# A change to a kernel

A Trainium2 kernel in Tile for eight cores. Each change is traced through the code before it is run; then its result is given, and at the end why.

## The inputs

From the reference program:

~~~python
D_MODEL = 1024
BATCH = 1
SEQ = 1024
DEPTH = 1
D_BRANCH = D_MODEL
N_BRANCH = 3
CONV_K = 31
HGRN_HEAD = 128
HGRN_HEADS = D_BRANCH // HGRN_HEAD
HGRN_CHUNK = 64
FOX_HEAD = 64
FOX_HEADS = D_BRANCH // FOX_HEAD
Q_BLOCK = 128
EPS = 1e-6
SPLIT_SIZES = (D_BRANCH, D_BRANCH, D_BRANCH,
               D_BRANCH, D_BRANCH, D_BRANCH, D_BRANCH,
               D_BRANCH, D_BRANCH, D_BRANCH, D_BRANCH, FOX_HEADS,
               N_BRANCH * D_MODEL)
N_IN = sum(SPLIT_SIZES)
kernel_name = 'hybrid_conv_hgrn2_fox_gated'
_drawn_inputs = setup_float32
def setup_float32(seed: int = 0) -> dict:
    key = jax.random.key(0)
    ks = jax.random.split(key, 15)
    nrm = jax.random.normal
    return {
        'x': nrm(ks[0], (BATCH, SEQ, D_MODEL), jnp.float32),
        'norm_g': 1.0 + 0.02 * nrm(ks[1], (DEPTH, D_MODEL), jnp.float32),
        'w_in': nrm(ks[2], (DEPTH, D_MODEL, N_IN), jnp.float32) * D_MODEL ** -0.5,
        'conv_w': nrm(ks[3], (DEPTH, CONV_K, D_BRANCH), jnp.float32) * CONV_K ** -0.5,
        'conv_b': 0.02 * nrm(ks[4], (DEPTH, D_BRANCH), jnp.float32),
        'conv_ln_g': 1.0 + 0.02 * nrm(ks[5], (DEPTH, D_BRANCH), jnp.float32),
        'conv_ln_b': 0.02 * nrm(ks[6], (DEPTH, D_BRANCH), jnp.float32),
        'hgrn_lb_logits': 0.5 * nrm(ks[7], (DEPTH, D_BRANCH), jnp.float32),
        'hgrn_norm_g': 1.0 + 0.02 * nrm(ks[8], (DEPTH, D_BRANCH), jnp.float32),
        'fox_f_bias': 2.0 + 0.1 * nrm(ks[9], (DEPTH, FOX_HEADS), jnp.float32),
        'fox_qn_g': 1.0 + 0.02 * nrm(ks[10], (DEPTH, FOX_HEAD), jnp.float32),
        'fox_kn_g': 1.0 + 0.02 * nrm(ks[11], (DEPTH, FOX_HEAD), jnp.float32),
        'w_branch': nrm(ks[12], (DEPTH, N_BRANCH, D_BRANCH, D_MODEL), jnp.float32) * D_BRANCH ** -0.5,
        'w_out': nrm(ks[13], (DEPTH, D_MODEL, D_MODEL), jnp.float32) * (0.5 * D_MODEL ** -0.5),
    }
def setup_float32(seed=0):
    import zlib
    import numpy as np
    out = dict(_drawn_inputs(seed))
    spreads = {}
    factors = {'norm_g': 8.0,
     'conv_b': 32.439,
     'conv_ln_g': 48.739,
     'conv_ln_b': 48.325,
     'hgrn_norm_g': 37.629,
     'fox_f_bias': 8.0,
     'fox_qn_g': 8.0,
     'fox_kn_g': 8.0}
    for name, (base, spread) in spreads.items():
        noise = np.random.default_rng([zlib.crc32(name.encode()), seed]).standard_normal(out[name].shape)
        drawn = base * np.exp(spread * noise) if base else spread * noise
        out[name] = __import__('jax').numpy.asarray(drawn.astype(out[name].dtype))
    for name, factor in factors.items():
        out[name] = (out[name] * factor).astype(out[name].dtype)
    return out
def setup_inputs():
    return {k: jnp.asarray(v).astype(jnp.bfloat16) for k, v in setup_float32(0).items()}
~~~

## The kernel

This version passes the check below. Parts that the changes do not touch are left out, as marked.

~~~python
import concourse.bass as bass
from concourse import mybir
from concourse.replica_groups import CoreAddress, get_dma_mask_from_physical, logical_to_physical_core_id
dt = mybir.dt
AF = mybir.ActivationFunctionType
ALU = mybir.AluOpType
AX = mybir.AxisListType
ET = mybir.EngineType
GROUP = [list(range(8))]
B16 = dt.bfloat16
F32 = dt.float32
ALL = ("core_a", "core_b", "hbm")
OFF = dict(a_val=0, a_glu=1024, a_gate=2048, b_q=3072, b_f=4096, b_i=5120, b_gate=6144,
           c_q=7168, c_k=8192, c_v=9216, c_gate=10240, c_f=11264, merge=11280)
def input_shard_spec():
    return {
        "x": (None, ALL, None),
        "conv_w": (None, None, ALL),
        "conv_b": (None, ALL),
        "conv_ln_g": (None, ALL),
        "conv_ln_b": (None, ALL),
        "hgrn_norm_g": (None, ALL),
        "fox_f_bias": (None, ALL),
    }
def kernel(tc, ins, outs):
    nc = tc.nc
    with tc.sbuf_pool(name="cst", bufs=1) as cst, \
            tc.sbuf_pool(name="wk", bufs=2) as wkp, tc.psum_pool(name="ps", bufs=1) as ps:
        pid = nc.sync.partition_id()
        with tc.manual_schedule(engines={ET.PE, ET.SP, ET.Pool}):
            body(tc, nc, ins, outs, pid, cst, wkp, ps)
def body(tc, nc, ins, outs, pid, cst, wkp, ps):
    V, S, G, PE, SY = nc.vector, nc.scalar, nc.gpsimd, nc.tensor, nc.sync
# ... lines 34 to 36 left out
    def mm():
        return ps.tile([128, 512], F32, name="mm", tag="mm", bufs=6)
    def tt():
        return ps.tile([128, 8, 128], B16, name="tt", tag="tt", bufs=2)
    KS = [0, 2, 5, 8]
    def kj(k):
        j = 0 if k < 2 else 1 if k < 5 else 2
        return j, k - KS[j]
    last_dve, last_pe, last_act = [None], [None], [None]
    TAGS = dict(yp="w_b_f", yct="w_b_q", ysq="w_c_q", zz="w_b_gate", ya="w_a_glu", A="w_a_val", yb="w_a_gate", yc="w_c_gate",
                KT="w_c_k", Sb="thg", yaT="uph", ybT="k1", mixT="FP", mix="f", gth="W", on="PL2", wo0="hT0", wo1="hT1", wo2="hT2", ycT0="q0", ycT1="Qs", xA="w_b_f", oqA="w_b_q", oqB="w_c_q", zer="Sf0", junk="sga", h="sgb", E2="E")
    for n in ("wm0", "wm1", "wm2", "wb0", "wb1", "wb2", "full"):
        TAGS[n] = "big"
    def sb(shape, d, name):
        tag = TAGS.get(name, name)
        return cst.tile(shape, d, name=name, tag=tag, bufs=4 if tag == "big" else 1)
    def w4(name, shape=(128, 512)):
        return wkp.tile(list(shape), F32, name=name, tag="w4", bufs=4)
    def w2(name, shape=(128, 512)):
        return wkp.tile(list(shape), B16, name=name, tag="w2", bufs=5)
    xown = sb([128, 1024], B16, "xown")
# ... lines 58 to 61 left out
    G.affine_select(out=idm[:], in_=ones[:], pattern=[[-1, 128]], compare_op=ALU.is_equal, fill=0.0, base=0, channel_multiplier=1)
    sel = sb([128, 36], B16, "sel")
    for q in range(4):
        G.affine_select(out=sel[32 * q:32 * q + 32], in_=ones[32 * q:32 * q + 32, 0:36], pattern=[[1, 36]], compare_op=ALU.is_equal, fill=0.0, base=-30 - q, channel_multiplier=1)
# ... lines 66 to 71 left out
    S.dma_start(out=vecs[0:8], in_=ins["norm_g"].rearrange("a (k d) -> (a k) d", k=8))
    wts = {}
    def load_w(n):
        t = sb([128, 8, 128], B16, "w_" + n)
        SY.dma_start(out=t[:], in_=wk[:, :, bass.ds(pid * 128 + OFF[n], 128)])
        wts[n] = t
# ... lines 78 to 99 left out
    with tc.collective(replica_groups=GROUP, shared_outs=[t[:] for t in hT], sems=3) as cc:
# ... lines 101 to 103 left out
        V.scalar_tensor_tensor(out=junk[:, 640:1024], in0=xown[:, 640:1024], scalar=1.0 / 1024, in1=xown[:, 640:1024], op0=ALU.mult, op1=ALU.mult, accum_out=ss[:, 3:4])
        V.scalar_tensor_tensor(out=ss[:, 1:2], in0=ss[:, 0:1], scalar=1e-6, in1=ss[:, 3:4], op0=ALU.add, op1=ALU.add)
        G.tensor_tensor(out=ss[:, 2:3], in0=ss[:, 1:2], in1=mhalf[:, 0:1], op=ALU.pow)
        mE = sb([128, 64], dt.int16, "mE")
        G.affine_select(out=mE[:], in_=i64[:], pattern=[[-2, 64]], compare_op=ALU.is_equal, fill=0.0, base=0, channel_multiplier=1)
        mO = sb([128, 64], dt.int16, "mO")
        G.affine_select(out=mO[:], in_=i64[:], pattern=[[-2, 64]], compare_op=ALU.is_ge, fill=0.0, base=0, channel_multiplier=1)
        G.affine_select(out=mO[:], in_=mO[:], pattern=[[2, 64]], compare_op=ALU.is_ge, fill=0.0, base=1, channel_multiplier=-1)
        masks = {}
        def mk_mask(H):
            nb = 64 // H
            m = sb([128, 64], dt.int16, "msk%d" % H)
            mv = m[:].rearrange("p (n h) -> p n h", h=H)
            G.affine_select(out=mv, in_=i64[:].rearrange("p (n h) -> p n h", h=H), pattern=[[-2 * H, nb], [0, H]], compare_op=ALU.is_ge, fill=0.0, base=0, channel_multiplier=1)
            G.affine_select(out=mv, in_=mv, pattern=[[2 * H, nb], [0, H]], compare_op=ALU.is_ge, fill=0.0, base=H - 1, channel_multiplier=-1)
            masks[H] = m
        mk_mask(2)
        h = sb([128, 1024], B16, "h")
        V.tensor_scalar(out=h[:], in0=xown[:], scalar1=ss[:, 2:3], scalar2=None, op0=ALU.mult)
        pw = mm()
        def warm(n):
            for i in range(n):
                PE.matmul(pw[:, 0:128], lhsT=ones[:], rhs=ones[:], start=True, stop=True)
# ... lines 127 to 140 left out
        for j in range(3):
            cc.wait_inc(cc.sems[j], incs[j], acquire=[hT[j][:]])
    gth00 = sb([128, 4, 128], B16, "gth00")
    pw = mm()
# ... lines 145 to 159 left out
    for r, n in enumerate(("conv_ln_g", "conv_ln_b", "hgrn_norm_g")):
        SY.dma_start(out=vecs2[r:r + 1], in_=ins[n][:, :])
    for r, n in enumerate(("fox_qn_g", "fox_kn_g")):
        SY.dma_start(out=vecs2[3 + r:4 + r].rearrange("a (c d) -> a c d", c=2), in_=ins[n][:, :].unsqueeze(1).to_broadcast([1, 2, 64]))
    for q in range(4):
# ... lines 165 to 170 left out
    G.affine_select(out=trif[:], in_=onef[:], pattern=[[1, 128]], compare_op=ALU.is_ge, fill=0.0, base=0, channel_multiplier=-1)
# ... lines 172 to 175 left out
        G.affine_select(out=negm[64 * b:64 * b + 64], in_=zer[64 * b:64 * b + 64], pattern=[[-1, 192]], compare_op=ALU.is_ge, fill=-1e30, base=128 * b, channel_multiplier=1)
# ... lines 177 to 182 left out
    def hrhs(k, hf):
        j, kk = kj(k)
        return hT[j][:, 4 * hf:4 * hf + 4, kk, :]
    def proj(n, hf, ev):
        p = mm()
        for k in range(8):
            j, kk = kj(k)
            PE.matmul(p[:], lhsT=wts[n][:, k], rhs=hT[j][:, :, kk, 64 * hf:64 * hf + 64] if n == "c_q" else hrhs(k, hf), start=k == 0, stop=k == 7)
        ev(p, slice(512 * hf, 512 * hf + 512), hf)
    uph = sb([128, 4, 256], B16, "uph")
    thg = sb([128, 1024], B16, "thg")
    U = sb([128, 4, 264], B16, "U")
    V.memset(U[:, :, 0:8], 0.0)
    def ev_glu(p, sl, hf):
        S.activation(thg[:, sl], p[:], AF.Tanh, scale=0.5)
    def ev_val(p, sl, hf):
        V.scalar_tensor_tensor(out=uph[:, :, 128 * hf:128 * hf + 128].rearrange("p q u -> p u q"), in0=thg[:, sl].rearrange("p (u q) -> p u q", q=4), scalar=1.0,
                               in1=p[:].rearrange("p (u q) -> p u q", q=4), op0=ALU.add, op1=ALU.mult)
    pgv = [(n, hf, mm()) for n in ("a_glu", "a_val") for hf in range(2)]
    for j, which in ((0, "a_glu"), (0, "a_val"), (1, "a_glu"), (1, "a_val"), (2, "a_glu"), (2, "a_val")):
        for n, hf, p in pgv:
# ... lines 204 to 207 left out
            if j == 2:
                (ev_glu if n == "a_glu" else ev_val)(p, slice(512 * hf, 512 * hf + 512), hf)
    for q in range(4):
        for g in range(4):
            SY.dma_start(out=U[32 * q:32 * q + 32, g, 8:264], in_=uph[32 * g:32 * g + 32, q, :])
    wm, wb = [], []
    def load_big(name, src, after=None):
        t = sb([128, 8, 1024], B16, name)
        if after is not None:
            for k in range(0, 8, 2):
                G.tensor_copy(t[:, k, 0:1], after)
        for k in range(0, 8, 2):
            SY.dma_start(out=t[:, k:k + 2], in_=src[128 * k:128 * k + 256].rearrange("(k p) n -> p k n", p=128))
        return t
    def load_wm(b):
        wm.append(load_big("wm%d" % b, w_d[:, OFF["merge"] + 1024 * b:OFF["merge"] + 1024 * b + 1024]))
    wm.append(wm0)
    for k in range(0, 8, 4):
        SY.dma_start(out=wm0[:, k:k + 4, 512:1024], in_=wm0_src[:, k:k + 4, 512:1024])
    load_wm(1)
    load_wm(2)
    hg = sb([128, 8], F32, "hg")
    gqk = sb([128, 1], F32, "gqk")
    def consts2(ref):
        vT2_ps = tt()
        with tc.issue_after(ref.ins):
            PE.transpose(vT2_ps[:, 0, 0:8], vecs2[:], idm[0:8, 0:8])
        V.tensor_copy(vT[:, 8:16], vT2_ps[:, 0, 0:8])
        V.tensor_scalar(out=hg[:, 0:2], in0=vT[:, 8:10], scalar1=0.5, scalar2=None, op0=ALU.mult)
        V.tensor_scalar(out=hg[:, 4:6], in0=vT[:, 8:10], scalar1=0.25, scalar2=None, op0=ALU.mult)
        V.tensor_scalar(out=hg[:, 2:3], in0=vT[:, 10:11], scalar1=0.5, scalar2=None, op0=ALU.mult)
        V.tensor_tensor(out=gqk[:], in0=vT[:, 11:12], in1=vT[:, 12:13], op=ALU.mult)
        V.tensor_scalar(out=gqk[:], in0=gqk[:], scalar1=0.125, scalar2=None, op0=ALU.mult)
    f = sb([128, 1024], F32, "f")
    k1 = sb([128, 1024], B16, "k1")
    q0 = sb([128, 1024], B16, "q0")
    Qs = sb([128, 1024], B16, "Qs")
    Ks = sb([128, 1024], B16, "Ks")
    def ev_f(p, sl, hf):
        th = w4("thf")
        S.activation(th[:], p[:], AF.Tanh, scale=0.5)
        V.tensor_scalar(out=f[:, sl], in0=th[:], scalar1=0.5, scalar2=0.5, op0=ALU.mult, op1=ALU.add)
        V.tensor_scalar(out=k1[:, sl], in0=th[:], scalar1=-0.5, scalar2=0.5, op0=ALU.mult, op1=ALU.add)
    def ev_silu2(dst):
        def fn(p, sl, hf):
            th = w2("ths")
            S.activation(th[:], p[:], AF.Tanh, scale=0.5)
            V.scalar_tensor_tensor(out=dst[:, sl], in0=th[:], scalar=1.0, in1=p[:], op0=ALU.add, op1=ALU.mult)
        return fn
    i32 = sb([128, 32], B16, "i32")
    for q in range(4):
        V.tensor_copy(i32[32 * q:32 * q + 32], idm[32 * q:32 * q + 32, 32 * q:32 * q + 32])
    W = sb([128, 144, 32], B16, "W")
    Tt = sb([128, 144], B16, "Tt")
    def conv_w(gs):
      if 0 in gs:
        pT = mm()
        for g in range(4):
            PE.matmul(pT[:, 36 * g:36 * g + 36], lhsT=cwd[:, g].rearrange("p q c -> p (q c)"), rhs=sel[:], start=True, stop=True)
        V.tensor_copy(Tt[:], pT[:, 0:144])
      for g in gs:
            (G if g == 3 else V).tensor_tensor(out=W[:, 36 * g:36 * g + 36], in0=Tt[:, 36 * g:36 * g + 36].unsqueeze(2).to_broadcast([128, 36, 32]),
                                               in1=i32[:].unsqueeze(1).to_broadcast([128, 36, 32]), op=ALU.mult)
    vb = sb([128, 8, 128], B16, "vb")
    vc = sb([128, 8, 128], B16, "vc")
    fl = sb([128, 8, 2], F32, "fl")
    def tokv(i):
        p = mm()
        for k in range(8):
            last_pe[0] = PE.matmul(p[:, 0:258], lhsT=hT[kj(k)[0]][:, i, kj(k)[1], :], rhs=wtok[:, k], start=k == 0, stop=k == 7)
        S.activation(vb[:, i], p[:, 0:128], AF.Copy)
        S.activation(vc[:, i], p[:, 128:256], AF.Copy, scale=0.5)
        V.tensor_tensor(out=fl[:, i], in0=p[:, 256:258], in1=fb[:], op=ALU.add)
    A = sb([128, 8, 128], B16, "A")
    G.memset(A[:], 0.0)
# ... lines 283 to 287 left out
    LP = {}
    def lad_even():
        p = mm()
        for c in range(8):
            PE.matmul(p[:, 64 * c:64 * c + 64], lhsT=k1[:, 128 * c:128 * c + 128], rhs=q0v[:, c, :, 0], start=True, stop=True)
        G.tensor_tensor(out=ksv[:, :, 0], in0=k1v[:, :, 0], in1=fv[:, :, 1], op=ALU.mult)
        G.tensor_copy(ksv[:, :, 1], k1v[:, :, 1])
        V.tensor_tensor(out=Qs[:], in0=q0[:], in1=f[:], op=ALU.mult)
        V.copy_predicated(Av[:, :, :, 0], mE[:].unsqueeze(1).to_broadcast([128, 8, 64]), p[:].rearrange("p (c t) -> p c t", c=8))
    def up(H, PL, npl):
        pv2 = PL[:].rearrange("p (n two) -> p n two", two=2)
        n2 = npl // 2
        qv_ = Qs[:].rearrange("p (n two h) -> p n two h", two=2, h=H)
        kv_ = Ks[:].rearrange("p (n two h) -> p n two h", two=2, h=H)
        nPL = sb([128, n2], F32, "PL%d" % (2 * H))
        V.tensor_tensor(out=nPL[:], in0=pv2[:, :, 0], in1=pv2[:, :, 1], op=ALU.mult)
        if H >= 2:
            G.tensor_tensor(out=kv_[:, :, 0, :], in0=kv_[:, :, 0, :], in1=pv2[:, :, 1].unsqueeze(2).to_broadcast([128, n2, H]), op=ALU.mult)
        V.tensor_tensor(out=qv_[:, :, 1, :], in0=qv_[:, :, 1, :], in1=pv2[:, :, 0].unsqueeze(2).to_broadcast([128, n2, H]), op=ALU.mult)
        return nPL, n2
    def lad_odd():
        p = mm()
        for c in range(8):
            PE.matmul(p[:, 64 * c:64 * c + 64], lhsT=Ks[:, 128 * c:128 * c + 128], rhs=q0v[:, c, :, 1], start=True, stop=True)
        LP[2] = up(1, f, 1024)
        V.copy_predicated(Av[:, :, :, 1], mO[:].unsqueeze(1).to_broadcast([128, 8, 64]), p[:].rearrange("p (c t) -> p c t", c=8))
    def lad(H):
        qc = Qs[:].rearrange("p (c n two h) -> p c n two h", c=8, two=2, h=H)
        Ah = A[:].rearrange("p c (n two h) -> p c n two h", two=2, h=H)
        nbk = 64 // H
        p = mm()
        for c in range(8):
            PE.matmul(p[:, 64 * c:64 * c + 64].rearrange("p (n h) -> p n h", h=H), lhsT=Ks[:, 128 * c:128 * c + 128], rhs=qc[:, c, :, 1, :], start=True, stop=True)
        LP[2 * H] = up(H, *LP[H])
        pv = p[:].rearrange("p (c n h) -> p c n h", c=8, h=H)
        mk = masks[H][:].rearrange("p (n h) -> p n h", h=H)
        V.copy_predicated(Ah[:, :, :, 1, :], mk.unsqueeze(1).to_broadcast([128, 8, nbk, H]), pv)
    Ka = [sb([128, 1024], B16, "Ka%d" % hd) for hd in range(2)]
    raws = {}
    stq = ps.tile([128, 512], F32, name="mm", tag="mm", bufs=6)
    def ev_qk(a):
        def fn(p, sl, hf):
            raw = wkp.tile([128, 512], F32, name="raw", tag="raw", bufs=4)
            S.activation(raw[:], p[:], AF.Copy)
            sq = w2("sqqk")
            S.activation(sq[:], p[:], AF.Square)
            raws[a, hf] = raw, sq
        return fn
    def qk_stats(a, hf):
        sq = raws[a, hf][1]
        for i4 in range(4):
            PE.matmul(stq[:, 0:32].rearrange("p (a h i) -> p a h i", a=2, h=2)[:, a, :, 4 * hf + i4], lhsT=sq[:, 128 * i4:128 * i4 + 128], rhs=b2[:], start=True, stop=True)
# ... lines 340 to 346 left out
    def small_f():
        flf = fl[:].rearrange("p a b -> p (a b)")
        V.scalar_tensor_tensor(out=la[:], in0=flf, scalar=-1.0, in1=flf, op0=ALU.mult, op1=ALU.min)
        S.activation(la[:], la[:], AF.Exp)
        S.activation(la[:], la[:], AF.Ln, bias=1.0)
        V.tensor_scalar(out=lsn[:].rearrange("p a b -> p (a b)"), in0=flf, scalar1=0.0, scalar2=None, op0=ALU.min)
        V.tensor_tensor(out=lsn[:].rearrange("p a b -> p (a b)"), in0=la[:], in1=lsn[:].rearrange("p a b -> p (a b)"), op=ALU.subtract)
    def rq_part(a, hf):
        v = lambda t: t[:, 0:32].rearrange("p (a h i) -> p a h i", a=2, h=2)[:, a, :, 4 * hf:4 * hf + 4]
        V.tensor_scalar(out=v(rqs), in0=v(stq), scalar1=1.0 / 64, scalar2=1e-6, op0=ALU.mult, op1=ALU.add)
        G.tensor_tensor(out=v(rqk), in0=v(rqs), in1=mhalf[:].rearrange("p (h i) -> p h i", h=2), op=ALU.pow)
    def rq_fin():
        G.tensor_copy(ST2[:, 0:32], rqk[:])
        G.tensor_tensor(out=ST2[:, 32:64], in0=rqk[:], in1=ST2[:, 0:32], op=ALU.subtract)
    E2l = []
    def mk_E2(n):
        if n == 0:
            E2l.append(sb([128, 2, 8, 128], B16, "E2"))
        E2 = E2l[0]
        ida = idm[:, 0:32].rearrange("p (a h i) -> p a h i", a=2, h=2)
        idb = idm[:, 32:64].rearrange("p (a h i) -> p a h i", a=2, h=2)
        a, hd = n // 2, n % 2
        G.tensor_tensor(out=E2[:, a, :, 64 * hd:64 * hd + 64], in0=ida[:, a, hd].unsqueeze(2).to_broadcast([128, 8, 64]),
                        in1=idb[:, a, hd].unsqueeze(2).to_broadcast([128, 8, 64]), op=ALU.add)
    def qk_apply_t():
        pS = tt()
        PE.transpose(pS[:, 0], ST2[:], idm[:])
        V.tensor_copy(STT2[:], pS[:, 0])
    def qk_apply(a, hf):
        p = mm()
        for i4 in range(4):
            PE.matmul(p[:, 128 * i4:128 * i4 + 128], lhsT=E2l[0][:, a, 4 * hf + i4], rhs=STT2[:], start=True, stop=True)
        raw = raws[a, hf][0]
        sl = slice(512 * hf, 512 * hf + 512)
        for hd in range(2):
            ps_ = slice(64 * hd, 64 * hd + 64)
            if a == 0:
                last_dve[0] = V.scalar_tensor_tensor(out=Qa[hd][ps_, sl], in0=raw[ps_], scalar=gqk[ps_], in1=p[ps_], op0=ALU.mult, op1=ALU.mult)
            else:
                last_dve[0] = V.tensor_tensor(out=Ka[hd][ps_, sl], in0=raw[ps_], in1=p[ps_], op=ALU.mult)
    lex = sb([128, 8, 2], F32, "lex")
    nF = sb([128, 8, 2], F32, "nF")
    FP = sb([128, 8, 128], B16, "FP")
    G.memset(FP[:], 0.0)
    def fcum1():
        V.memset(lex[:, 0], 0.0)
        for i in range(1, 8):
            V.tensor_tensor(out=lex[:, i], in0=lex[:, i - 1], in1=lsn[:, i - 1], op=ALU.add)
        pF = mm()
        PE.matmul(pF[:, 0:16], lhsT=trif[:], rhs=lsn[:].rearrange("p a b -> p (a b)"), start=True, stop=False)
        PE.matmul(pF[:, 0:16], lhsT=onef[:], rhs=lex[:].rearrange("p a b -> p (a b)"), start=False, stop=True)
        V.tensor_copy(nF[:].rearrange("p a b -> p (a b)"), pF[:, 0:16])
        for part in range(3):
            for hd in range(2):
                col = part + (64 if hd == 0 else 0)
                V.tensor_copy(FP[:, :, col], nF[:, :, hd])
                if part < 2:
                    V.tensor_tensor(out=nF[:, :, hd], in0=nF[:, :, hd], in1=FP[:, :, col], op=ALU.subtract)
    def fcum2():
        for hf in range(2):
            p = mm()
            for i in range(4):
                PE.matmul(p[:, 128 * i:128 * i + 128], lhsT=FP[:, 4 * hf + i], rhs=idm[:], start=True, stop=True)
            sl = slice(512 * hf, 512 * hf + 512)
            S.activation(Ka[0][64:128, sl], p[64:128], AF.Copy)
            S.activation(Ka[1][0:64, sl], p[0:64], AF.Copy)
    sg = {n: sb([128, 1024], B16, "sg" + n) for n in "abc"}
    yp = sb([128, 4, 256], B16, "yp")
    yct = sb([128, 4, 256], B16, "yct")
# ... lines 416 to 421 left out
    def conv_mm(gg):
        p = cps[gg] = mm()
        for g2 in range(2):
            g = 2 * gg + g2
            for m in range(9):
                PE.matmul(p[:, 256 * g2:256 * g2 + 256], lhsT=W[:, 36 * g + 4 * m:36 * g + 4 * m + 4, :].rearrange("p a c -> p (a c)"),
                          rhs=U[:, g, 8 - m:264 - m], start=m == 0, stop=m == 8)
    def conv_ev(gg):
        p = cps[gg]
        for g2 in range(2):
            g = 2 * gg + g2
            S.activation(yp[:, g], p[:, 256 * g2:256 * g2 + 256], AF.Identity, scale=0.5, bias=cb4[:, g:g + 1])
            S.activation(ysq[:, g], p[:, 256 * g2:256 * g2 + 256], AF.Square, scale=0.5, bias=cb4[:, g:g + 1])
            for q in range(4):
                SY.dma_start(out=yct[32 * g:32 * g + 32, q, :], in_=yp[32 * q:32 * q + 32, g, :])
# ... lines 437 to 439 left out
    STT = sb([128, 128], B16, "STT")
    ST = sb([128, 128], B16, "ST")
    V.memset(ST[:], 0.0)
    def conv_stats():
        pst = mm()
        for j, src in enumerate((yp, ysq)):
            po = pst[:, 8 * j:8 * j + 8].rearrange("p (q n) -> p q n", n=2)
            for uc in range(2):
                for g in range(4):
                    PE.matmul(po[:, :, uc], lhsT=src[:, g, 128 * uc:128 * uc + 128], rhs=q4[:], start=g == 0, stop=g == 3)
        V.tensor_copy(st[:], pst[:, 0:16])
        with tc.collective(replica_groups=GROUP, shared_outs=[sta[:]], sems=1) as cc:
            inc = cc.remote_dma_broadcast_einops(sta[:], st[:], remote_sem=cc.sems[0], repeat="R p f -> S p R f")
            cc.wait_inc(cc.sems[0], inc, acquire=[sta[:]])
    st2_i = [None]
    def conv_stats2():
        t4 = sb([128, 4, 16], F32, "t4")
# ... lines 457 to 459 left out
        rn = sb([128, 16], F32, "rn")
        G.tensor_tensor(out=t4[:], in0=sta[:, 0:4], in1=sta[:, 4:8], op=ALU.add)
        G.tensor_tensor(out=t2[:], in0=t4[:, 0:2], in1=t4[:, 2:4], op=ALU.add)
        G.tensor_tensor(out=tot[:], in0=t2[:, 0], in1=t2[:, 1], op=ALU.add)
        G.tensor_scalar(out=tot[:, 0:8], in0=tot[:, 0:8], scalar1=-1.0 / 1024, scalar2=None, op0=ALU.mult)
        G.tensor_scalar(out=tot[:, 8:16], in0=tot[:, 8:16], scalar1=1.0 / 1024, scalar2=None, op0=ALU.mult)
        G.tensor_tensor(out=var[:], in0=tot[:, 0:8], in1=tot[:, 0:8], op=ALU.mult)
        G.tensor_tensor(out=var[:], in0=tot[:, 8:16], in1=var[:], op=ALU.subtract)
        G.tensor_scalar(out=var[:], in0=var[:], scalar1=0.0, scalar2=1e-6, op0=ALU.max, op1=ALU.add)
        G.tensor_tensor(out=rn[:, 0:8], in0=var[:], in1=mhalf[:], op=ALU.pow)
        G.tensor_tensor(out=rn[:, 8:16], in0=tot[:, 0:8], in1=rn[:, 0:8], op=ALU.mult)
        G.tensor_copy(ST[:, 0:16], rn[:])
        st2_i[0] = G.tensor_tensor(out=ST[:, 32:48], in0=rn[:], in1=ST[:, 0:16], op=ALU.subtract)
    def conv_t():
        pS = tt()
        PE.transpose(pS[:, 0], ST[:], idm[:])
        V.tensor_copy(STT[:], pS[:, 0])
    ycT = {}
    E = sb([128, 16, 128], B16, "E")
    ya = sb([128, 1024], B16, "ya")
    zz = sb([128, 4, 256], B16, "zz")
    def conv_apply(hf):
        pr, pn = mm(), mm()
        for i in range(4):
            PE.matmul(pr[:, 128 * i:128 * i + 128], lhsT=E[:, 4 * hf + i], rhs=STT[:], start=True, stop=True)
            PE.matmul(pn[:, 128 * i:128 * i + 128], lhsT=E[:, 8 + 4 * hf + i], rhs=STT[:], start=True, stop=True)
        sl = slice(512 * hf, 512 * hf + 512)
        z1 = w4("z1")
        V.tensor_tensor(out=z1[:], in0=yf[:, sl], in1=pr[:], op=ALU.mult)
        z2 = w4("z2")
        V.tensor_tensor(out=z2[:], in0=z1[:], in1=pn[:], op=ALU.add)
        th = w2("thz")
        S.activation(th[:], z2[:], AF.Tanh, scale=hg[:, 0:1], bias=hg[:, 1:2])
        z3 = w2("z3")
        S.activation(z3[:], z2[:], AF.Identity, scale=hg[:, 4:5], bias=hg[:, 5:6])
        V.scalar_tensor_tensor(out=zz[:].rearrange("p q u -> p (q u)")[:, sl], in0=th[:], scalar=1.0, in1=z3[:], op0=ALU.add, op1=ALU.mult)
        G.tensor_tensor(out=ya[:].rearrange("p (u q) -> p u q", q=4)[:, :, 2 * hf:2 * hf + 2], in0=zz[:, 2 * hf:2 * hf + 2].rearrange("p q u -> p u q"),
                        in1=sg["a"][:].rearrange("p (u q) -> p u q", q=4)[:, :, 2 * hf:2 * hf + 2], op=ALU.mult)
    def a2a(src, name, t=128):
        dst = sb([128, 8, t], B16, name)
        with tc.collective(replica_groups=GROUP, shared_outs=[dst[:]], sems=1) as cc:
            inc = cc.remote_dma_broadcast_einops(dst[:], src.rearrange("p (s t) -> p s t", s=8) if t == 128 else src, remote_sem=cc.sems[0], rearrange="R p S f -> S p R f")
            cc.wait_inc(cc.sems[0], inc, acquire=[dst[:]])
        return dst
    KT = sb([128, 8, 128], B16, "KT")
    Sb = sb([128, 8, 128], B16, "Sb")
    Sf = [sb([128, 128], F32, "Sf%d" % i) for i in range(2)]
    yb = sb([128, 1024], B16, "yb")
    def st_t():
        pK = tt()
        for c in range(8):
            PE.transpose(pK[:, c], Ks[:, 128 * c:128 * c + 128], idm[:])
        S.activation(KT[:], pK[:], AF.Copy)
    def st_kv(hf):
        PL = LP[128][0]
        p = mm()
        cs = [c for c in range(4 * hf, 4 * hf + 4) if c < 7]
        for c in cs:
            PE.matmul(p[:, 128 * (c % 4):128 * (c % 4) + 128], lhsT=KT[:, c], rhs=vb[:, c], start=True, stop=True)
        for c in cs:
            dst = Sf[c % 2]
            if c == 0:
                V.tensor_copy(dst[:], p[:, 0:128])
            else:
                V.scalar_tensor_tensor(out=dst[:], in0=Sf[(c + 1) % 2][:], scalar=PL[:, c:c + 1], in1=p[:, 128 * (c % 4):128 * (c % 4) + 128], op0=ALU.mult, op1=ALU.add)
            S.activation(Sb[:, c + 1], dst[:], AF.Copy)
    oss = sb([128, 24], F32, "oss")
    on = sb([128, 8, 128], B16, "on")
    def st_out(hf):
        po = mm()
        for c4 in range(4):
            c = 4 * hf + c4
            o = po[:, 128 * c4:128 * c4 + 128]
            PE.matmul(o, lhsT=A[:, c], rhs=vb[:, c], start=True, stop=c == 0)
            if c > 0:
                PE.matmul(o, lhsT=Qs[:, 128 * c:128 * c + 128], rhs=Sb[:, c], start=False, stop=True)
        jk = w2("osq")
        for c4 in range(4):
            S.activation(jk[:, 128 * c4:128 * c4 + 128], po[:, 128 * c4:128 * c4 + 128], AF.Square, accum_out=oss[:, 4 * hf + c4:4 * hf + c4 + 1])
        o4 = slice(4 * hf, 4 * hf + 4)
        V.tensor_scalar(out=oss[:, 8 + 4 * hf:12 + 4 * hf], in0=oss[:, o4], scalar1=1.0 / 128, scalar2=4e-6, op0=ALU.mult, op1=ALU.add)
        G.tensor_tensor(out=oss[:, 16 + 4 * hf:20 + 4 * hf], in0=oss[:, 8 + 4 * hf:12 + 4 * hf], in1=mhalf[:, 0:4], op=ALU.pow)
        V.tensor_tensor(out=on[:, o4], in0=po[:].rearrange("p (c v) -> p c v", c=4), in1=oss[:, 16 + 4 * hf:20 + 4 * hf].unsqueeze(2).to_broadcast([128, 4, 128]), op=ALU.mult)
    def st_fin():
        pT2 = tt()
        for c in range(8):
            PE.transpose(pT2[:, c], on[:, c], idm[:])
        V.scalar_tensor_tensor(out=yb[:].rearrange("p (c t) -> p c t", c=8), in0=pT2[:], scalar=hg[:, 2:3], in1=sg["b"][:].rearrange("p (c t) -> p c t", c=8), op0=ALU.mult, op1=ALU.mult)
    yc = sb([128, 2, 8, 64], B16, "yc")
    nm = sb([128, 8, 2, 2], F32, "nm")
    den = sb([128, 8, 2, 2], F32, "den")
    Ps, PTs, yqs = {}, {}, {}
    def qsl(h, j, hd):
        return Qa[hd][:, 512 * h + 128 * j:512 * h + 128 * j + 128]
    def att_a(h, j, hd):
        L, i = 256 * (j + 1) - 64 * (1 - h), 4 * h + j
        sp = []
        qs = qsl(h, j, hd)
        pieces = [(0, 512), (512, L)]
        for pi, (c0, c1) in enumerate(pieces):
            s = mm()
            last = c1 == L
            e = c1 - 192 if last else c1
            if e > c0:
                PE.matmul(s[:, 0:e - c0], lhsT=qs, rhs=Ka[hd][:, c0:e], start=True, stop=True)
            if last:
                PE.matmul(s[:, e - c0:c1 - c0], lhsT=qs, rhs=Ka[hd][:, e:c1], start=True, stop=False)
                PE.matmul(s[:, e - c0:c1 - c0], lhsT=idm[:], rhs=negm[:], start=False, stop=True)
            V.tensor_reduce(out=nm[:, i, hd, pi:pi + 1], in_=s[:, 0:c1 - c0], axis=AX.X, op=ALU.max, negate=True)
            sp.append(s)
        V.tensor_tensor(out=nm[:, i, hd, 0:1], in0=nm[:, i, hd, 0:1], in1=nm[:, i, hd, 1:2], op=ALU.min)
        P = wkp.tile([128, 1024], B16, name="P", bufs=3)
        if h == 0:
            V.memset(P[:, L:L + 64], 0.0)
        for pi, (c0, c1) in enumerate(pieces):
            S.activation(P[:, c0:c1], sp[pi][:, 0:c1 - c0], AF.Exp, bias=nm[:, i, hd, 0:1], accum_out=den[:, i, hd, pi:pi + 1])
        V.tensor_tensor(out=den[:, i, hd, 0:1], in0=den[:, i, hd, 0:1], in1=den[:, i, hd, 1:2], op=ALU.add)
        V.reciprocal(den[:, i, hd, 0:1], den[:, i, hd, 0:1])
        Ps[h, j, hd] = P
    def att_b(h, j, hd):
        n = 2 * j + 2
        pt = tt()
        for c in range(n):
            PE.transpose(pt[:, c], Ps[h, j, hd][:, 128 * c:128 * c + 128], idm[:])
        PT = wkp.tile([128, 8, 128], B16, name="PT", bufs=3)
        if hd == 0:
            V.tensor_copy(PT[:, 0:n], pt[:, 0:n])
        else:
            S.activation(PT[:, 0:n], pt[:, 0:n], AF.Copy)
        PTs[h, j, hd] = PT
    def att_c(h, j, hd):
        n = 2 * j + 2
        pv = mm()
        for c in range(n):
            PE.matmul(pv[:, 0:64], lhsT=PTs[h, j, hd][:, c], rhs=vc[:, c, 64 * hd:64 * hd + 64], start=c == 0, stop=c == n - 1)
        if hd == 0:
            yqs[h, j] = wkp.tile([128, 128], B16, name="yq", bufs=3)
        V.tensor_scalar(out=yqs[h, j][:, 64 * hd:64 * hd + 64], in0=pv[:, 0:64], scalar1=den[:, 4 * h + j, hd, 0:1], scalar2=None, op0=ALU.mult)
    def att_d(h, j):
        pq = tt()
        PE.transpose(pq[:, 0], yqs[h, j][:], idm[:])
        V.tensor_tensor(out=yc[:, h, 2 * j:2 * j + 2], in0=pq[:, 0].rearrange("p (b t) -> p b t", b=2),
                        in1=sg["c"][:].rearrange("p (b h t) -> p b h t", h=2, t=64)[:, 2 * j:2 * j + 2, h], op=ALU.mult)
    def att2_a(h, j):
        L, i = 256 * (j + 1) - 64 * (1 - h), 4 * h + j
        one = mm() if j == 0 else None
        sp = []
        for hd in range(2):
            s = one[:, 256 * hd:256 * hd + L] if one is not None else mm()[:, 0:L]
            qs = qsl(h, j, hd)
            if L > 192:
                PE.matmul(s[:, 0:L - 192], lhsT=qs, rhs=Ka[hd][:, 0:L - 192], start=True, stop=True)
            PE.matmul(s[:, L - 192:L], lhsT=qs, rhs=Ka[hd][:, L - 192:L], start=True, stop=False)
            PE.matmul(s[:, L - 192:L], lhsT=idm[:], rhs=negm[:], start=False, stop=True)
            if one is None:
                V.tensor_reduce(out=nm[:, i, hd, 0:1], in_=s, axis=AX.X, op=ALU.max, negate=True)
            sp.append(s)
        if one is not None:
            V.tensor_reduce(out=nm[:, i, :, 0], in_=one[:].rearrange("p (h k) -> p h k", h=2)[:, :, 0:L], axis=AX.X, op=ALU.max, negate=True)
        P = wkp.tile([128, 1024], B16, name="P", bufs=3)
# ... lines 620 to 625 left out
    def att2_b(h, j):
        n = 2 * j + 2
        pt = tt()
        for hd in range(2):
            for c in range(n):
                PE.transpose(pt[:, hd * n + c], Ps[h, j][:, 512 * hd + 128 * c:512 * hd + 128 * c + 128], idm[:])
        PT = wkp.tile([128, 8, 128], B16, name="PT", bufs=3)
        S.activation(PT[:, 0:2 * n], pt[:, 0:2 * n], AF.Copy)
        PTs[h, j] = PT
    def att2_c(h, j):
        n = 2 * j + 2
        pv = mm()
        for hd in range(2):
            for c in range(n):
                PE.matmul(pv[:, 64 * hd:64 * hd + 64], lhsT=PTs[h, j][:, hd * n + c], rhs=vc[:, c, 64 * hd:64 * hd + 64], start=c == 0, stop=c == n - 1)
        yqs[h, j] = wkp.tile([128, 128], B16, name="yq", bufs=3)
        V.tensor_tensor(out=yqs[h, j][:].rearrange("p (h v) -> p h v", h=2), in0=pv[:, 0:128].rearrange("p (h v) -> p h v", h=2),
                        in1=den[:, 4 * h + j, :, 0].unsqueeze(2).to_broadcast([128, 2, 64]), op=ALU.mult)
    gth = sb([128, 3, 8, 128], B16, "gth")
    mix = sb([128, 8, 128], F32, "mix")
    mixT = sb([128, 8, 128], B16, "mixT")
    yT = {}
    def merge(b, hf):
        p = mm()
        for i in range(4):
            ii = 4 * hf + i
            for k in range(8):
                last_pe[0] = PE.matmul(p[:, 128 * i:128 * i + 128], lhsT=wm[b][:, k, 128 * ii:128 * ii + 128], rhs=hown[kj(k)[0]][:, kj(k)[1]], start=k == 0, stop=k == 7)
        S.activation(gth[:, b, 4 * hf:4 * hf + 4].rearrange("p i t -> p (i t)"), p[:], AF.Tanh, scale=0.5)
    def branch(b, hf):
        p = mm()
        for i in range(4):
            ii = 4 * hf + i
            for c in range(8):
                PE.matmul(p[:, 128 * i:128 * i + 128], lhsT=wb[b][:, c, 128 * ii:128 * ii + 128], rhs=yT[b][:, c], start=c == 0, stop=c == 7)
        sl = slice(4 * hf, 4 * hf + 4)
        pv = p[:].rearrange("p (i t) -> p i t", i=4)
        if b == 0:
            V.scalar_tensor_tensor(out=mix[:, sl], in0=gth00[:] if hf == 0 else gth[:, b, sl], scalar=1.0, in1=pv, op0=ALU.add, op1=ALU.mult)
        else:
            t = w4("tmix", (128, 4, 128))
            V.scalar_tensor_tensor(out=t[:], in0=gth[:, b, sl], scalar=1.0, in1=pv, op0=ALU.add, op1=ALU.mult)
            G.tensor_tensor(out=mix[:, sl], in0=mix[:, sl], in1=t[:], op=ALU.add)
    def branch2(h, hf):
        p = mm()
        ts = slice(64 * h, 64 * h + 64)
        for i in range(4):
            ii = 4 * hf + i
            for c in range(8):
                PE.matmul(p[:, 64 * i:64 * i + 64], lhsT=wb[2][:, c, 128 * ii:128 * ii + 128], rhs=ycT[h][:, c], start=c == 0, stop=c == 7)
        sl = slice(4 * hf, 4 * hf + 4)
        t = w4("tmix", (128, 4, 64))
        V.scalar_tensor_tensor(out=t[:], in0=gth[:, 2, sl, ts], scalar=1.0, in1=p[:, 0:256].rearrange("p (i t) -> p i t", i=4), op0=ALU.add, op1=ALU.mult)
        V.tensor_tensor(out=mixT[:, sl, ts], in0=mix[:, sl, ts], in1=t[:], op=ALU.add)
    def mk_E():
        G.tensor_tensor(out=E[:], in0=idm[:, 0:16].unsqueeze(2).to_broadcast([128, 16, 128]), in1=idm[:, 32:48].unsqueeze(2).to_broadcast([128, 16, 128]), op=ALU.add)
    def late(fn, ref):
        with tc.issue_after(ref[0].ins):
            fn()
    def gate(n, hf):
        proj(n + "_gate", hf, ev_silu2(sg[n]))
    for hf in range(2):
        proj("b_f", hf, ev_f)
    conv_w([0, 1, 2])
    for hf in range(2):
        proj("b_q", hf, ev_silu2(q0))
    tokv(0)
    tokv(1)
    lad_even()
    conv_w([3])
    mk_E2(0)
    mk_E2(1)
    tokv(2)
    tokv(3)
    lad_odd()
    tokv(4)
    tokv(5)
    lad(2)
    tokv(6)
    tokv(7)
    lad(4)
# ... lines 707 to 740 left out
    conv_stats2()
    wb.append(load_big("wb0", ins["w_branch"][0, 0], after=sta[:, 7, 15:16]))
    mk_E()
    qk_apply(0, 0)
    fcum2()
    st_t()
    gate("a", 1)
    st_kv(0)
    units = [u for h in (1, 0) for u in ((h, 3, 0), (h, 3, 1), (h, 2, 0), (h, 2, 1), (h, 1), (h, 0))]
    nu = len(units)
    def do(n, one, two):
        (one if len(units[n]) == 3 else two)(*units[n])
    def load_wo():
        for j in range(3):
            t = sb([128, KS[j + 1] - KS[j], 1024], B16, "wo%d" % j)
            SY.dma_start(out=t[:], in_=ins["w_out"][0, 128 * KS[j]:128 * KS[j + 1]].rearrange("(k p) n -> p k n", p=128))
            wo.append(t)
    wo = []
    xA = sb([64, 1024], B16, "xA")
    steps = {n: [] for n in range(nu)}
    steps[0] += [lambda: st_kv(1), lambda: gate("c", 0)]
    steps[1] += [lambda: gate("c", 1), conv_t, load_wo]
    steps[2] += [lambda: st_out(0), lambda: merge(1, 0), lambda: conv_apply(0)]
    steps[3] += [lambda: st_out(1), lambda: conv_apply(1), lambda: merge(1, 1), lambda: yT.__setitem__(0, a2a(ya[:], "yaT"))]
    steps[4] += [lambda: merge(2, 0), lambda: (st_fin(), yT.__setitem__(1, a2a(yb[:], "ybT")))]
    steps[5] += [lambda: merge(2, 1), lambda: SY.dma_start(out=gscr[:, 1:2], in_=yT[1][0:1, 7, 0:1]),
                 lambda: wb.append(load_big("wb2", ins["w_branch"][0, 2]))]
    steps[6] += [lambda: branch(0, 0)]
    steps[7] += [lambda: branch(0, 1), lambda: SY.dma_start(out=xA[:], in_=ins["x"][0, 64:128, :]),
]
    steps[8] += [lambda: branch(1, 0)]
    steps[9] += [lambda: branch(1, 1)]
    steps[10] += [lambda: branch2(1, 0)]
    steps[11] += [lambda: branch2(1, 1)]
    wb.append(load_big("wb1", ins["w_branch"][0, 1]))
    pend = []
    do(0, att_a, att2_a)
    merge(0, 1)
    do(1, att_a, att2_a)
    def step(n):
        if n + 2 < nu:
            do(n + 2, att_a, att2_a)
        do(n, att_b, att2_b)
        if n in (7, 8):
            while pend:
                att_d(*pend.pop(0))
            if n == 7:
                ycT[1] = a2a(yc[:, 1], "ycT1", 64)
        for fn in steps[n]:
            fn()
        while pend and n >= 2:
            att_d(*pend.pop(0))
        do(n, att_c, att2_c)
        if len(units[n]) == 2 or units[n][2] == 1:
            pend.append(units[n][:2])
    for n in range(10):
        step(n)
    oqA = sb([64, 1024], B16, "oqA")
    oqB = sb([64, 1024], B16, "oqB")
    def oproj_mm(h, ps2, ih):
        for n in range(8):
            for i in range(4 * ih, 4 * ih + 4):
                PE.matmul(ps2[n // 4][:, 64 * (n % 4):64 * (n % 4) + 64], lhsT=wo[kj(i)[0]][:, kj(i)[1], 128 * n:128 * n + 128], rhs=mixT[:, i, 64 * h:64 * h + 64],
                          start=n % 4 == 0 and i == 0, stop=n % 4 == 3 and i == 7)
    def oproj_ev(h, ps2):
        oT = [w2("oT%d" % s2, (128, 4, 64)) for s2 in range(2)]
        S.activation(oT[0][:].rearrange("p n t -> p (n t)"), ps2[0][:, 0:256], AF.Copy, scale=0.5)
        V.tensor_scalar(out=oT[1][:].rearrange("p n t -> p (n t)"), in0=ps2[1][:, 0:256], scalar1=0.5, scalar2=None, op0=ALU.mult)
        return oT
    def oproj_fin(h, o, xr, oT):
        for s2 in range(2):
            pt = tt()
            for n in range(4):
                PE.transpose(pt[0:64, n], oT[s2][:, n], idm[:])
            for q in ([0] if h == 1 else [0, 1]):
                w = 512 if h == 1 else 256
                c0 = 512 * s2 + w * q
                V.tensor_tensor(out=o[:, c0:c0 + w], in0=pt[0:64].rearrange("p n c -> p (n c)")[:, w * q:w * q + w], in1=xr[0:64, c0:c0 + w], op=ALU.add)
    jobs = []
    for h, src, w, t in ((1, oqA, 512, wb[0]), (0, oqB, 256, wb[1])):
        full = t[0:64].rearrange("p k n -> p (k n)")
        for q in range(1024 // w):
            jobs.append((h, src[:, w * q:w * q + w], w * q, w * q + w, full[:, 8 * w * q:8 * w * q + 8 * w].rearrange("p (r f) -> p r f", r=8)))
    ycT[0] = sb([128, 8, 64], B16, "ycT0")
    with tc.collective(replica_groups=GROUP, shared_outs=[wb[0][0:64], wb[1][0:64], ycT[0][:]], sems=1 + len(jobs)) as cc:
        step(10)
        step(11)
        psA = [mm(), mm()]
        oproj_mm(1, psA, 0)
        while pend:
            att_d(*pend.pop(0))
        inc = cc.remote_dma_broadcast_einops(ycT[0][:], yc[:, 0], remote_sem=cc.sems[len(jobs)], rearrange="R p S f -> S p R f")
        cc.wait_inc(cc.sems[len(jobs)], inc, acquire=[ycT[0][:]])
        oproj_mm(1, psA, 1)
        oTA = oproj_ev(1, psA)
        oproj_fin(1, oqA, xA, oTA)
        branch2(0, 0)
        branch2(0, 1)
        psB = [mm(), mm()]
        oproj_mm(0, psB, 0)
        oproj_mm(0, psB, 1)
        oproj_fin(0, oqB, xown, oproj_ev(0, psB))
        for h in (1, 0):
            mine = [(q, j) for q, j in enumerate(jobs) if j[0] == h]
            for arm in tc.SwitchCoreId([ET.Pool], n=128):
                rank = arm.logical % 8
                root = arm.logical - rank
                phys = [logical_to_physical_core_id(root + r, arm.node_id_4) for r in range(8)]
                masks_ = [get_dma_mask_from_physical(c, phys[0]) for c in phys]
                for q, (hh, o, c0, c1, v) in mine:
                    cc.remote_dma(v[:, rank], o, remote_sem=cc.sems[q], pid=CoreAddress.from_physical(phys[0]).pnc,
                                  routing_id=arm.pa.rid, dma_engine_mask=masks_[rank])
                if rank == 0:
                    for q, (hh, o, c0, c1, v) in mine:
                        cc.wait_inc(cc.sems[q], sum(bin(m).count("1") for m in masks_), acquire=[v])
            for q, (hh, o, c0, c1, v) in mine:
                SY.dma_start(out=out[0].rearrange("(r h t) f -> t h r f", h=2, t=64)[:, h, :, c0:c1], in_=v)
~~~

## The check

Each version is built for the chip and then run in the instruction-level simulator with its race detector on. The run must end, and the outputs must be finite and agree with the reference within bounds. A version can fail by a data race, a semaphore race, a deadlock, NaN or inf, wrong values, a read of memory that it has not written, or a refusal by the build. The simulator fills memory that was never written with NaN and refuses most reads of bytes that still belong to an earlier tile. Tile gives a tile its slot at its first write; tiles of one tag take their slots in the order in which the code first writes them, while other ready work may be reordered; a deadlock over slots is found when the kernel is built. The race detector takes semaphore waits and drains, with what follows from them, as order. Queue order serves between TensorE's matmuls and transposes, except in the row-tile case below; on another engine it does not order a compute instruction's write after an earlier compute instruction's read, whatever the distance. It also counts as data races, when nothing orders them, two engines on one PSUM bank and 32-partition quadrant, reads included; two matmuls from different row tiles of one tiling mode into one bank and quadrant; and two Pool instructions in which different Q7 cores both read or both write the same 16 partitions, the cores being counted from each operand's start partition. A wait on an engine's compute instruction covers its earlier compute instructions. Most reads of SBUF or PSUM bytes last written under another tensor's name are refused, padding included.

## Change 1, to the kernel above

~~~diff
--- before.py
+++ after.py
@@ -492,7 +492,8 @@
         S.activation(th[:], z2[:], AF.Tanh, scale=hg[:, 0:1], bias=hg[:, 1:2])
         z3 = w2("z3")
         S.activation(z3[:], z2[:], AF.Identity, scale=hg[:, 4:5], bias=hg[:, 5:6])
-        V.scalar_tensor_tensor(out=zz[:].rearrange("p q u -> p (q u)")[:, sl], in0=th[:], scalar=1.0, in1=z3[:], op0=ALU.add, op1=ALU.mult)
+        V.tensor_scalar(out=th[:], in0=th[:], scalar1=1.0, scalar2=None, op0=ALU.add)
+        G.tensor_tensor(out=zz[:].rearrange("p q u -> p (q u)")[:, sl], in0=th[:], in1=z3[:], op=ALU.mult)
         G.tensor_tensor(out=ya[:].rearrange("p (u q) -> p u q", q=4)[:, :, 2 * hf:2 * hf + 2], in0=zz[:, 2 * hf:2 * hf + 2].rearrange("p q u -> p u q"),
                         in1=sg["a"][:].rearrange("p (u q) -> p u q", q=4)[:, :, 2 * hf:2 * hf + 2], op=ALU.mult)
     def a2a(src, name, t=128):
@@ -544,7 +545,12 @@
         pT2 = tt()
         for c in range(8):
             PE.transpose(pT2[:, c], on[:, c], idm[:])
-        V.scalar_tensor_tensor(out=yb[:].rearrange("p (c t) -> p c t", c=8), in0=pT2[:], scalar=hg[:, 2:3], in1=sg["b"][:].rearrange("p (c t) -> p c t", c=8), op0=ALU.mult, op1=ALU.mult)
+        sgb = sg["b"][:].rearrange("p (c t) -> p c t", c=8)
+        ybv = yb[:].rearrange("p (c t) -> p c t", c=8)
+        V.scalar_tensor_tensor(out=ybv[:, 0:4], in0=pT2[:, 0:4], scalar=hg[:, 2:3], in1=sgb[:, 0:4], op0=ALU.mult, op1=ALU.mult)
+        t = w2("ybt", (128, 4, 128))
+        S.activation(t[:], pT2[:, 4:8], AF.Copy, scale=hg[:, 2:3])
+        G.tensor_tensor(out=ybv[:, 4:8], in0=t[:], in1=sgb[:, 4:8], op=ALU.mult)
     yc = sb([128, 2, 8, 64], B16, "yc")
     nm = sb([128, 8, 2, 2], F32, "nm")
     den = sb([128, 8, 2, 2], F32, "den")
@@ -666,17 +672,17 @@
             t = w4("tmix", (128, 4, 128))
             V.scalar_tensor_tensor(out=t[:], in0=gth[:, b, sl], scalar=1.0, in1=pv, op0=ALU.add, op1=ALU.mult)
             G.tensor_tensor(out=mix[:, sl], in0=mix[:, sl], in1=t[:], op=ALU.add)
-    def branch2(h, hf):
+    def branch_h(b, h, hf):
         p = mm()
         ts = slice(64 * h, 64 * h + 64)
         for i in range(4):
             ii = 4 * hf + i
             for c in range(8):
-                PE.matmul(p[:, 64 * i:64 * i + 64], lhsT=wb[2][:, c, 128 * ii:128 * ii + 128], rhs=ycT[h][:, c], start=c == 0, stop=c == 7)
+                PE.matmul(p[:, 64 * i:64 * i + 64], lhsT=wb[b][:, c, 128 * ii:128 * ii + 128], rhs=ycT[h][:, c] if b == 2 else yT[b][:, c, ts], start=c == 0, stop=c == 7)
         sl = slice(4 * hf, 4 * hf + 4)
         t = w4("tmix", (128, 4, 64))
-        V.scalar_tensor_tensor(out=t[:], in0=gth[:, 2, sl, ts], scalar=1.0, in1=p[:, 0:256].rearrange("p (i t) -> p i t", i=4), op0=ALU.add, op1=ALU.mult)
-        V.tensor_tensor(out=mixT[:, sl, ts], in0=mix[:, sl, ts], in1=t[:], op=ALU.add)
+        V.scalar_tensor_tensor(out=t[:], in0=gth[:, b, sl, ts], scalar=1.0, in1=p[:, 0:256].rearrange("p (i t) -> p i t", i=4), op0=ALU.add, op1=ALU.mult)
+        V.tensor_tensor(out=(mixT if b == 2 else mix)[:, sl, ts], in0=mix[:, sl, ts], in1=t[:], op=ALU.add)
     def mk_E():
         G.tensor_tensor(out=E[:], in0=idm[:, 0:16].unsqueeze(2).to_broadcast([128, 16, 128]), in1=idm[:, 32:48].unsqueeze(2).to_broadcast([128, 16, 128]), op=ALU.add)
     def late(fn, ref):
@@ -768,10 +774,11 @@
     steps[6] += [lambda: branch(0, 0)]
     steps[7] += [lambda: branch(0, 1), lambda: SY.dma_start(out=xA[:], in_=ins["x"][0, 64:128, :]),
 ]
-    steps[8] += [lambda: branch(1, 0)]
-    steps[9] += [lambda: branch(1, 1)]
-    steps[10] += [lambda: branch2(1, 0)]
-    steps[11] += [lambda: branch2(1, 1)]
+    psA = []
+    steps[8] += [lambda: branch_h(1, 1, 0), lambda: branch_h(1, 1, 1)]
+    steps[9] += [lambda: branch_h(2, 1, 0), lambda: branch_h(2, 1, 1)]
+    steps[10] += [lambda: psA.extend([mm(), mm()]), lambda: oproj_mm(1, psA, 0), lambda: oproj_mm(1, psA, 1)]
+    steps[11] += [lambda: oproj_fin(1, oqA, xA, oproj_ev(1, psA)), lambda: branch_h(1, 0, 0)]
     wb.append(load_big("wb1", ins["w_branch"][0, 1]))
     pend = []
     do(0, att_a, att2_a)
@@ -793,8 +800,6 @@
         do(n, att_c, att2_c)
         if len(units[n]) == 2 or units[n][2] == 1:
             pend.append(units[n][:2])
-    for n in range(10):
-        step(n)
     oqA = sb([64, 1024], B16, "oqA")
     oqB = sb([64, 1024], B16, "oqB")
     def oproj_mm(h, ps2, ih):
@@ -816,42 +821,47 @@
                 w = 512 if h == 1 else 256
                 c0 = 512 * s2 + w * q
                 V.tensor_tensor(out=o[:, c0:c0 + w], in0=pt[0:64].rearrange("p n c -> p (n c)")[:, w * q:w * q + w], in1=xr[0:64, c0:c0 + w], op=ALU.add)
+    ycT[0] = sb([128, 8, 64], B16, "ycT0")
+    for n in range(10):
+        step(n)
     jobs = []
-    for h, src, w, t in ((1, oqA, 512, wb[0]), (0, oqB, 256, wb[1])):
+    for h, src, w, t in ((1, oqA, 512, wb[0]), (0, oqB, 256, wm[2])):
         full = t[0:64].rearrange("p k n -> p (k n)")
         for q in range(1024 // w):
             jobs.append((h, src[:, w * q:w * q + w], w * q, w * q + w, full[:, 8 * w * q:8 * w * q + 8 * w].rearrange("p (r f) -> p r f", r=8)))
-    ycT[0] = sb([128, 8, 64], B16, "ycT0")
-    with tc.collective(replica_groups=GROUP, shared_outs=[wb[0][0:64], wb[1][0:64], ycT[0][:]], sems=1 + len(jobs)) as cc:
-        step(10)
-        step(11)
-        psA = [mm(), mm()]
-        oproj_mm(1, psA, 0)
-        while pend:
-            att_d(*pend.pop(0))
-        inc = cc.remote_dma_broadcast_einops(ycT[0][:], yc[:, 0], remote_sem=cc.sems[len(jobs)], rearrange="R p S f -> S p R f")
-        cc.wait_inc(cc.sems[len(jobs)], inc, acquire=[ycT[0][:]])
-        oproj_mm(1, psA, 1)
-        oTA = oproj_ev(1, psA)
-        oproj_fin(1, oqA, xA, oTA)
-        branch2(0, 0)
-        branch2(0, 1)
-        psB = [mm(), mm()]
-        oproj_mm(0, psB, 0)
-        oproj_mm(0, psB, 1)
-        oproj_fin(0, oqB, xown, oproj_ev(0, psB))
-        for h in (1, 0):
-            mine = [(q, j) for q, j in enumerate(jobs) if j[0] == h]
+    with tc.collective(replica_groups=GROUP, shared_outs=[wb[0][0:64], wm[2][0:64], ycT[0][:]], sems=1 + len(jobs)) as cc:
+        def arms(plan):
             for arm in tc.SwitchCoreId([ET.Pool], n=128):
                 rank = arm.logical % 8
                 root = arm.logical - rank
                 phys = [logical_to_physical_core_id(root + r, arm.node_id_4) for r in range(8)]
                 masks_ = [get_dma_mask_from_physical(c, phys[0]) for c in phys]
-                for q, (hh, o, c0, c1, v) in mine:
-                    cc.remote_dma(v[:, rank], o, remote_sem=cc.sems[q], pid=CoreAddress.from_physical(phys[0]).pnc,
-                                  routing_id=arm.pa.rid, dma_engine_mask=masks_[rank])
-                if rank == 0:
-                    for q, (hh, o, c0, c1, v) in mine:
+                for what, q in plan:
+                    _, o, _, _, v = jobs[q]
+                    if what == "send":
+                        cc.remote_dma(v[:, rank], o, remote_sem=cc.sems[q], pid=CoreAddress.from_physical(phys[0]).pnc,
+                                      routing_id=arm.pa.rid, dma_engine_mask=masks_[rank])
+                    elif rank == 0:
                         cc.wait_inc(cc.sems[q], sum(bin(m).count("1") for m in masks_), acquire=[v])
-            for q, (hh, o, c0, c1, v) in mine:
+        def store(qs):
+            for q in qs:
+                h, o, c0, c1, v = jobs[q]
                 SY.dma_start(out=out[0].rearrange("(r h t) f -> t h r f", h=2, t=64)[:, h, :, c0:c1], in_=v)
+        step(10)
+        step(11)
+        arms([("send", 0)])
+        while pend:
+            att_d(*pend.pop(0))
+        inc = cc.remote_dma_broadcast_einops(ycT[0][:], yc[:, 0], remote_sem=cc.sems[len(jobs)], rearrange="R p S f -> S p R f")
+        cc.wait_inc(cc.sems[len(jobs)], inc, acquire=[ycT[0][:]])
+        arms([("wait", 0), ("send", 1), ("wait", 1)])
+        store([0, 1])
+        branch_h(1, 0, 1)
+        branch_h(2, 0, 0)
+        branch_h(2, 0, 1)
+        psB = [mm(), mm()]
+        oproj_mm(0, psB, 0)
+        oproj_mm(0, psB, 1)
+        oproj_fin(0, oqB, xown, oproj_ev(0, psB))
+        arms([(w, q) for w in ("send", "wait") for q in range(2, 6)])
+        store(range(2, 6))
~~~

### Trace

1. The diff in order.
   - conv_apply: the `zz` product splits into a V in-place add on `th` and a Pool multiply (tag w2).
   - st_fin: `yb` splits into a V half and an ACT-plus-Pool half, with a new w2 tile `ybt`. ACT and V both read `pT2`, one bank.
   - branch2 becomes `branch_h(b, h, hf)`. It adds b=1 over half the tokens, with an in-place V update of `mix`.
   - steps 8 to 11 are redistributed. `psA` (two mm tiles) is taken in step 10, and oproj for h=1 runs in steps 10 and 11.
   - `ycT[0]` and the step loop move. Jobs 2 to 5 land in `wm[2]` instead of `wb[1]`.
   - The tail: `arms(plan)` runs three times, and job 0 is sent before the `ycT[0]` broadcast.

2. conv_apply. `th`, `z3` and `zz` are SBUF bf16 tiles of 128 partitions, legal on Pool. The V add covers exactly the bytes it reads, so no partial overlap arises. Pool writes `zz[:, sl]`, then reads the same half for `ya`. For hf=0, sl is 0:512, which is q 0 and 1, the slice `2*hf:2*hf+2`. Every operand starts at partition 0, so each core meets its own partitions, and Tile tracks the write and the read. The value is still (1+tanh)·z3, with one more bf16 rounding.

3. st_fin. `pT2` is 8·128·2 = 2048 bytes, one bank. Can V on `pT2[:, 0:4]` collide with ACT on `pT2[:, 4:8]`? The Trainium skill's PSUM page counts two simultaneous reads of one bank and quadrant as a collision, even at disjoint columns. Both accesses go through one tile, and Tile's bank tracker serializes two engines on one bank within a tensor. `tokv` has the same pairing (`vc` on ACT, `fl` on V). The question closes on that tracker.

4. The ACT op reads PSUM bf16 at an aligned offset and writes SBUF bf16. Its scale `hg[:, 2:3]` is [128,1] F32, filled in consts2; the ScalarE page allows a per-partition pointer scale. `t` is 4·128·2 = 1024 bytes, the same as other w2 tiles. Its slot frees when Pool has written `ybv[:, 4:8]`. The two halves cover c 0–3 and 4–7, so a2a(yb) reads complete data.

5. Could Pool's fixed order deadlock here? The new `yb` op follows a2a(ya). Even with that wait on Pool, each peer's ya send depends only on its step 3 or earlier, and no earlier instruction needs the late `yb` half. No cycle forms.

6. branch_h data. Step 6 and 7 branch(0, hf) write all of `mix`. Step 8 runs (1,1,0) and (1,1,1), adding b=1 to columns 64:128 for i 0–3 and 4–7, with rhs `yT[1][:, c, 64:128]`, [128,64]. Step 9 runs (2,1,0) and (2,1,1), reading those `mix` columns into `mixT`. For h=0 the order is (1,0,0) in step 11, then (1,0,1), (2,0,0), (2,0,1). Each b=2 call follows the matching b=1 call. `gth` planes 1 and 2 are complete after steps 3 and 5. No term is lost or doubled.

7. Is `ycT[1]` ready one step earlier? Step 7 issues its a2a. Unit 5, (1,0), enters pend in step 5 and is drained in step 6, so `yc[:, 1]` is whole. Step 9 reads with an acquire; PE may stall, but those sends do not depend on later PE work. `wb[2]` was requested in step 5.

8. psA. `psA = []` is filled by the first step-10 lambda, and oproj_mm then runs ih=0 and ih=1. For bank 0, n=0, i=0 clears the bank's bits. n=1, 2 and 3 at i=0 find clear bits and overwrite; i=1..7 add. Both banks finish with i=7. `mixT[:, i, 64:128]` was completed in step 9, and `wo` in step 1. PSUM pressure: the two psA tiles live until oproj_ev in step 11, and only the `pv` of unit 10 comes between them and it. Six slots suffice, and release needs only psA's own matmuls. `xA` was loaded in step 7.

9. Late names. `oqA`, `oqB`, `oproj_*` and `ycT[0]` are bound before the moved loop. `arms` and `store` are bound before use.

10. The landing buffer `wm[2]`. Tag big has four slots: wm0, wm1, wm2, wb0 fill them; wb1 needs the slot of wm0, and wb2 that of wm1 (last read by merge(1,1), step 3). Extending wm2 to the end blocks neither. The last weight read of wm2 is merge(2,1), step 5; that of wb0 is branch(0,1), step 7. Both precede the collective, whose `shared_outs` now names `wm[2][0:64]`. `wb[1]`, still read by `branch_h(1,0,1)` inside it, is no longer a target. Four jobs of 8·256 = 2048 elements end at 8192, exactly 8·1024.

11. The semaphores. There are 1+6 = 7: sems 0–5 for jobs, `cc.sems[6]` for the broadcast. Each job semaphore receives one send per core, and rank 0 waits once for the sum of the mask bits. Splitting send 0 from wait 0 puts no second meaning on sem 0.

12. Does an early send 0 lose the order the broadcast's wait gave? Job 0 targets `wb[0]`, unread since step 7, and the collective declares it as a shared output. Where the builder places the ready wait relative to a switch arm is not printed, so nothing follows from it.

13. Cross-core waiting. Core 0's Pool does send 0, broadcast, wait 6, wait 0, send 1, wait 1. Peers do send 0, broadcast, wait 6, send 1. Every awaited send precedes the wait that could block it. The att_d calls between use no Pool. Later sends 2–5 precede waits 2–5, and the intervening branch_h work has no Pool instruction.

14. Stores. `store([0, 1])` follows the acquires of both views; `store(range(2, 6))` follows its own. Ranks other than 0 read weights already written under wb0 and wm2, so nothing unwritten is met. oqA columns 0:512 and 512:1024 are both written by oproj_fin before the first send.

15. Weighing. att2_a and conv_stats2 have parts left out, but the changes do not turn on them. Nothing printed fails. The riskiest new access is the remote write of jobs 2–5 into `wm[2]`, closed by `shared_outs=[wb[0][0:64], wm[2][0:64], ycT[0][:]]` with merge(2,1) back in step 5. The residual doubt is the first remote send inside a switch arm. The forecast is a pass.

Verdict before the run: it passes the check (chance of passing: 76 in 100).

### Result

The version passed the check.

## Why change 1 passed

A near version failed with a data race:

~~~text
concourse.bass_interp.WorkerRaceCondition: Worker process crashed during simulation: 1 (exit code 1)
Worker 1 raised bass_rust.RaceCondition: Multi-core race on wb1_1087: prior op issued by core 0, current op issued by core 3 (detected on core 0)
WRITE(wb1_1087) without proper synchronization with prior op READ(wb1_1087) which is core 0 PE instruction #2403, but this WRITE is only synchronized with core 0 PE instructions through #2370.
Prior Instruction I-4787 :  PE Ldweights in=[dt.bfloat16@wb1_1087_set+768:[[8192, 128], [1, 128]]] tile_size=(128, 128) tile_position=(0, 0)  layer=timed_kernel
[cut]
~~~

From that version to this one:

~~~diff
--- before.py
+++ after.py
@@ -826,9 +826,9 @@
         step(n)
     jobs = []
-    for h, src, w, t in ((1, oqA, 512, wb[0]), (0, oqB, 256, wb[1])):
+    for h, src, w, t in ((1, oqA, 512, wb[0]), (0, oqB, 256, wm[2])):
         full = t[0:64].rearrange("p k n -> p (k n)")
         for q in range(1024 // w):
             jobs.append((h, src[:, w * q:w * q + w], w * q, w * q + w, full[:, 8 * w * q:8 * w * q + 8 * w].rearrange("p (r f) -> p r f", r=8)))
-    with tc.collective(replica_groups=GROUP, shared_outs=[wb[0][0:64], wb[1][0:64], ycT[0][:]], sems=1 + len(jobs)) as cc:
+    with tc.collective(replica_groups=GROUP, shared_outs=[wb[0][0:64], wm[2][0:64], ycT[0][:]], sems=1 + len(jobs)) as cc:
         def arms(plan):
             for arm in tc.SwitchCoreId([ET.Pool], n=128):
~~~

The riskiest place is the landing buffer of jobs 2 to 5. Remote cores write it, and the collective is opened before `step(10)` and `step(11)`, so weights may still be read inside it.

`branch_h(1, 0, 0)` in step 11 and `branch_h(1, 0, 1)` after `store([0, 1])` both read `wb[1]` inside the collective. Opening the collective does not make peers wait for this core's later reads of a buffer named in `shared_outs`; such a read needs an order of its own. That reading rests on the message: core 3's write to `wb1_1087` was synchronized with core 0's PE instructions only through #2370, while the read was #2403. The message prints `wb1_1087_set+768`. With a row step of 8192 elements, 768 is column 128·6 of plane 0, so the read is likely `branch_h(1, 0, 1)` at ii=6.

The version here names `wm[2]` in both the job tuple `(0, oqB, 256, wm[2])` and `shared_outs=[wb[0][0:64], wm[2][0:64], ycT[0][:]]`. Its last weight read is `merge(2, 1)` in step 5, and that of `wb[0]` is `branch(0, 1)` in step 7. Both come before the collective. In the kernel before the change, `wb[1]` was safe because `branch(1, 1)` finished with it in step 9.

On a chip. No chip run of this version is shown, and a pass in the simulator leaves that open.

The trace in hindsight. The forecast was right. Step 10 decided it: `wm[2]` is last read in step 5, while `wb[1]` is "still read by `branch_h(1,0,1)` inside" the collective.

Step 13 is false in "Core 0's Pool does send 0, broadcast, wait 6, wait 0, send 1, wait 1": `cc.wait_inc` by default executes nothing and holds no engine; later accesses to the acquired buffers wait.

Step 8 is false in "release needs only psA's own matmuls": both slots also need the reads in `oproj_ev`, one on ACT and one on V.

Step 12 left open the order of the early send inside a switch arm; the pass settles it for the simulator. Step 5 reasoned from a hypothetical Pool wait.

To carry over. When computation is moved inside a collective, check for each buffer in `shared_outs` that this core's last read of its old contents comes before the collective opens or has an order of its own before the peers' writes.
